# A change to a kernel

A Trainium2 kernel in Tile. Each change is traced through the code before it is run; then its result is given, and at the end why.

## The inputs

From the reference program:

~~~python
D_MODEL = 2048
BATCH = 1
SEQ = 512
DEPTH = 1
N_HEADS_MLA = 8
Q_LORA_RANK = 512
KV_LORA_RANK = 512
QK_NOPE_DIM = 128
QK_ROPE_DIM = 64
QK_HEAD_DIM = QK_NOPE_DIM + QK_ROPE_DIM
V_HEAD_DIM = 128
MLA_WIDTH = N_HEADS_MLA * V_HEAD_DIM
N_HEADS_SB = 8
SB_HEAD_DIM = 128
SB_WIDTH = N_HEADS_SB * SB_HEAD_DIM
D_FF = -(-8 * D_MODEL // (3 * 256)) * 256
D_IN = Q_LORA_RANK + KV_LORA_RANK + QK_ROPE_DIM + 3 * SB_WIDTH + 2 * D_MODEL
Q_BLOCK = 128
ROPE_THETA = 10000.0
EPS = 1e-6
kernel_name = "hybrid_mla_stickbreaking_gated_block"
_drawn_inputs = setup_inputs
def setup_inputs(seed: int = 0) -> dict:
    key = jax.random.key(seed)
    ks = jax.random.split(key, 24)
    f32 = jnp.float32
    def nrm(k, shape, fan_in):
        return jax.random.normal(k, shape, f32) * (fan_in ** -0.5)
    def gain(k, n):
        return 1.0 + 0.02 * jax.random.normal(k, (DEPTH, n), f32)
    x = jax.random.normal(ks[0], (BATCH, SEQ, D_MODEL), f32)
    c = jax.random.normal(ks[1], (BATCH, D_MODEL), f32)
    offset = jax.random.randint(ks[2], (BATCH, 1), 0, 1024, dtype=jnp.int32)
    positions = offset + jnp.arange(SEQ, dtype=jnp.int32)[None, :]
    return {
        "x": x,
        "c": c,
        "positions": positions,
        "w_ada": nrm(ks[3], (DEPTH, D_MODEL, 6 * D_MODEL), D_MODEL),
        "b_ada": 0.02 * jax.random.normal(ks[4], (DEPTH, 6 * D_MODEL), f32),
        "g_norm1": gain(ks[5], D_MODEL),
        "g_norm2": gain(ks[6], D_MODEL),
        "w_in": nrm(ks[7], (DEPTH, D_MODEL, D_IN), D_MODEL),
        "g_q_latent": gain(ks[8], Q_LORA_RANK),
        "g_kv_latent": gain(ks[9], KV_LORA_RANK),
        "w_uq": nrm(ks[10], (DEPTH, Q_LORA_RANK, N_HEADS_MLA * QK_HEAD_DIM), Q_LORA_RANK),
        "w_ukv": nrm(ks[11], (DEPTH, KV_LORA_RANK, N_HEADS_MLA * (QK_NOPE_DIM + V_HEAD_DIM)), KV_LORA_RANK),
        "g_q_head": gain(ks[12], QK_HEAD_DIM),
        "g_k_head": gain(ks[13], QK_HEAD_DIM),
        "w_proj_mla": nrm(ks[14], (DEPTH, MLA_WIDTH, D_MODEL), MLA_WIDTH),
        "w_proj_sb": nrm(ks[15], (DEPTH, SB_WIDTH, D_MODEL), SB_WIDTH),
        "w_out": nrm(ks[16], (DEPTH, D_MODEL, D_MODEL), D_MODEL),
        "w_ffn_in": nrm(ks[17], (DEPTH, D_MODEL, 2 * D_FF), D_MODEL),
        "w_ffn_out": nrm(ks[18], (DEPTH, D_FF, D_MODEL), D_FF),
    }
def setup_inputs(seed=0):
    import zlib
    import numpy as np
    out = dict(_drawn_inputs(seed))
    spreads = {}
    factors = {'g_norm1': 6.739,
     'g_norm2': 4.083,
     'g_q_latent': 8.0,
     'g_kv_latent': 8.0,
     'g_q_head': 8.0,
     'g_k_head': 8.0}
    for name, (base, spread) in spreads.items():
        noise = np.random.default_rng([zlib.crc32(name.encode()), seed]).standard_normal(out[name].shape)
        drawn = base * np.exp(spread * noise) if base else spread * noise
        out[name] = __import__('jax').numpy.asarray(drawn.astype(out[name].dtype))
    for name, factor in factors.items():
        out[name] = (out[name] * factor).astype(out[name].dtype)
    return out
~~~

## The kernel

This version passes the check below. Parts that the changes do not touch are left out, as marked.

~~~python
import math
from contextlib import ExitStack
import numpy as np
import concourse.bass as bass
import concourse.tile as tile
from concourse import mybir
from concourse._compat import with_exitstack
F32 = mybir.dt.float32
F32R = mybir.dt.float32r
BF16 = mybir.dt.bfloat16
I32 = mybir.dt.int32
AF = mybir.ActivationFunctionType
ALU = mybir.AluOpType
P = 128
T = 512
NT = T // P
D = 2048
KD = D // P
LAT = 512
KL = LAT // P
H = 8
DFF = 5632
FT = DFF // P
FG = FT // 4
# ... lines 25 to 61 left out
        self.tc, self.engine, self.on = tc, engine, False
# ... lines 63 to 90 left out
):
    nc = tc.nc
    vec, act, pe = Ordered(tc, nc.vector), Ordered(tc, nc.scalar), Ordered(tc, nc.tensor)
# ... lines 94 to 101 left out
    dp = ctx.enter_context(tc.tile_pool(name="dp", bufs=1, space=bass.MemoryType.DRAM))
    pp = ctx.enter_context(tc.tile_pool(name="pp", bufs=1, space=bass.MemoryType.PSUM))
    uid = [0]
    def nm(s):
        uid[0] += 1
        return f"{s}_{uid[0]}"
    def t2(name, dtype=F32, w=T):
        return tp.tile([P, w], dtype, tag="t2", name=nm(name))
    gpark = [dp.tile([P, T], F32, name=f"gpark_{g}") for g in range(NE + NF)]
    ypark = [dp.tile([P, T], F32, name=f"ypark_{g}") for g in range(H)]
    xpark = [dp.tile([P, T], F32, name=f"xpark_{g}") for g in range(KD)]
    onesw = ep.tile([P, T], F32, name="onesw")
    nc.gpsimd.memset(onesw, 1.0)
    PSB = {"mm": 3, "s": 2, "t": 2, "y": 1}
    def ps(tag, w=T):
# ... lines 117 to 123 left out
    ident = consts[:, 0:P]
# ... lines 125 to 138 left out
    vec.tensor_copy(identb, ident)
# ... lines 140 to 146 left out
    def sync_dma(dst, src):
        tc.keep_in_program_order(nc.sync.dma_start(dst, src))
    def load(src, w=2048):
        raw = rp.tile([P, w], F32, tag="raw", name=nm("raw"))
        sync_dma(raw, src)
        return raw
    def split_w(raw, a, b):
        hi = wp.tile([P, b - a], F32R, tag="whi", name=nm("whi"), bufs=3)
        lo = wp.tile([P, b - a], F32R, tag="wlo", name=nm("wlo"), bufs=3)
        act.copy(hi, raw[:, a:b])
        vec.tensor_tensor(lo, raw[:, a:b], hi.bitcast(F32), ALU.subtract)
        return hi, lo
    def split_t(src, name):
        hi = t2(name + "h", F32R)
        lo = t2(name + "l", F32R)
        act.copy(hi, src)
        vec.tensor_tensor(lo, src, hi.bitcast(F32), ALU.subtract)
# ... lines 164 to 173 left out
    def step(fn, src=None, w=0, a=0, b=0):
        steps.append((fn, src, w, a, b))
    chunk_now = [None, None]
    def fetch(s):
        fn, src, w, a, b = s
        if chunk_now[0] is not src:
            chunk_now[0], chunk_now[1] = src, load(src, w)
# ... lines 181 to 198 left out
    cb = ep.tile([P, D], F32, name="cb")
    cps = []
    ctags = ("mm", "mm", "mm", "s")
    for i in range(D // T):
        cr = t2("crow")[0:1, :]
        nc.scalar.dma_start(cr, c_d[:, i * T:(i + 1) * T])
# ... lines 205 to 210 left out
    def ada_tile(name, j, src):
        ada_part(name, j, src)
# ... lines 213 to 216 left out
    def ada_part(name, j, src):
        raw = load(src)
# ... lines 219 to 227 left out
    for k in range(KD):
        t = t2("xt")
        sync_dma(t, xT[k * P:(k + 1) * P, :])
# ... lines 231 to 241 left out
    def diag_cols(r, c0):
# ... lines 243 to 246 left out
        for part in (rh, rl):
            dg = t2("diag", F32R)
            for t in range(NT):
                vec.tensor_scalar(dg[:, t * P:(t + 1) * P], ident, part[:, t:t + 1], None, ALU.mult)
# ... lines 251 to 255 left out
    def colsum(o, sq, first=True, last=True):
        for t in range(NT):
            pe.matmul(o[:, t:t + 1], sq[:, t * P:(t + 1) * P], ones[:, 0:1],
                             start=first and t == 0, stop=last, skip_group_check=True)
    def rstd_row(o, n, between=None):
# ... lines 261 to 263 left out
        if between:
            between()
# ... lines 266 to 268 left out
        act.copy(r, o)
# ... lines 270 to 285 left out
    def norm_tile(src, rstd, gs, sh, name):
        t = t2("nt")
        vec.scalar_tensor_tensor(t, src, gs, rstd, ALU.mult, ALU.mult)
# ... lines 289 to 322 left out
    vec.on = act.on = True
# ... lines 324 to 333 left out
    for i in range(D // T):
        act.copy(cb[:, i * T:(i + 1) * T], cps[i])
# ... lines 336 to 339 left out
    def between():
        vec.scalar_tensor_tensor(ada["gs1"][:, 0:1], ada["gs1"][:, 0:1], 1.0, col(C_G1), ALU.add, ALU.mult)
        ada_part("sh1", 0, w_ada[0])
    st["rstd1"] = rstd_row(o, D, between)
    vec.tensor_tensor(xt[0], xt[0], st["rstd1"], ALU.mult)
    h = []
    def make_h(k, early=False):
# ... lines 347 to 349 left out
        if not early:
# ... lines 351 to 363 left out
    LTAG = ("t", "t", "s", "s", "mm", "mm", "mm", "y")
# ... lines 365 to 373 left out
    def lat_half():
        st["part"] = []
        for m in range(8):
            t = t2("part")
            (act.copy if m % 2 else vec.tensor_copy)(t, st["lat"][m])
# ... lines 379 to 402 left out
    def gate_mm(g, half, w, start, stop):
        if start:
            gate_part[g] = ps("mm")
        dense(gate_part[g], h, 8, 8 * half, KD, w, start=start, stop=stop)
    def gate_save_half(g):
        t = t2("gpart")
        act.copy(t, gate_part[g])
# ... lines 410 to 441 left out
        vec.on = act.on = False
# ... lines 443 to 459 left out
    def kpe_mm(half, w):
        if half == 0:
            st["kpe"] = ps("mm")
# ... lines 463 to 492 left out
    def kpe_done():
        kr_raw, kpe_sq = rope(st.pop("kpe"), col(C_GKR))
        for j in range(2):
# ... lines 496 to 498 left out
            act.copy(hi[v], kr_raw[v])
            vec.tensor_tensor(x[v], kr_raw[v], hi[v].bitcast(F32), ALU.subtract)
            act.copy(x[z], kr_raw[z])
# ... lines 502 to 507 left out
    def transposes(src, n, pt, i, pr):
        o = ps("t")
        for c in range(n):
            pe.transpose(o[:, c * P:(c + 1) * P], src[:, c * P:(c + 1) * P], ident)
        off = (i - 2 * pr) * P
        ov = o[:, 0:n * P].rearrange("p (c q) -> p c q", q=P)
        for j0 in range(0, n, 2):
# ... lines 515 to 518 left out
            act.copy(hv, ov[:, j0:j1])
# ... lines 520 to 534 left out
    def evac_v(banks):
        out = []
        for b in banks:
            hi, lo = t2("vh", F32R), t2("vl", F32R)
            act.copy(hi, b)
# ... lines 540 to 543 left out
    def gap(n=1):
        for _ in range(n):
# ... lines 546 to 584 left out
    def att_av(hd, pr):
# ... lines 586 to 589 left out
        if pr == 1:
            if hd.key[0] == "a":
                y = t2("y")
                act.copy(y, hd.y)
                nc.scalar.dma_start(ypark[hd.key[1]], y)
            else:
                y_sb[hd.key[1]] = split_t(hd.y, "yb")
            hd.y = None
    def mla_q(hd, w):
        p = ps("mm")
# ... lines 600 to 609 left out
    def mla_k(hd, w):
        p = ps("mm")
# ... lines 612 to 615 left out
    def mla_v(w, b):
        bank = ps("mm")
        for t in (2 * b, 2 * b + 1):
            for kk in range(KL):
                mm3(bank[:, (t % 2) * 256:(t % 2 + 1) * 256], sl(st["ckv"][kk], t * P, (t + 1) * P),
                    sl(w, kk * 256, (kk + 1) * 256), kk == 0, kk == KL - 1)
        return evac_v([bank])[0]
    def mla_rope_q(w):
        p = ps("mm")
        dense(p, st["cq"], KL, 0, KL, w)
        st["rps"] = p
    def mla_rope_fin():
        raw, sq = rope(st.pop("rps"), col(C_GQR))
        qr = []
        for j in range(2):
            q = t2("qr", F32R)
            v, z = halves[j], halves[1 - j]
            act.copy(q[v], raw[v])
# ... lines 634 to 637 left out
    def mla_chunk(w):
        src = w_mla[:, moff[0]:moff[0] + w]
        moff[0] += w
        return src
    src = mla_chunk(512)
    step(mla_rope_q, src, 512, 0, 512)
# ... lines 644 to 646 left out
    def gate_fill(n):
        for _ in range(n):
# ... lines 649 to 651 left out
            if st.get("fhalf", 0) == 0:
# ... lines 653 to 661 left out
    for hh in range(H):
        hd = Head()
        hd.key, hd.j = ("a", hh), hh % 2
# ... lines 665 to 667 left out
        last = hh == H - 1
# ... lines 669 to 671 left out
        else:
            sw = 1024 if last else 1536
        src = mla_chunk(sw)
# ... lines 675 to 679 left out
        step(qk, src, sw, 0, 1024)
# ... lines 681 to 684 left out
        if hd.j == 0:
# ... lines 686 to 688 left out
            step(v_part, src, sw, 1024, 2048)
        elif not last:
            step(mla_rope_q, src, sw, 1024, 1536)
# ... lines 692 to 702 left out
        else:
            gate_fill(1)
            if not last:
# ... lines 706 to 709 left out
    if st.get("fhalf", 0):
# ... lines 711 to 746 left out
    def sb_qk(hd, nme, half, w):
        if half == 0:
            st["sbp"] = ps("mm")
# ... lines 750 to 753 left out
    def sb_v(hd, c, w):
        if c == 0:
            st["vb"] = [ps("mm"), ps("mm")]
        for t in range(NT):
            for kk in range(4):
                k = 4 * c + kk
                mm3(st["vb"][t // 2][:, (t % 2) * 256:(t % 2 + 1) * 256], sl(h[k], t * P, (t + 1) * P),
                    sl(w, kk * 256, (kk + 1) * 256),
# ... lines 762 to 766 left out
    for hp in range(H // 2):
        vt = []
        for j in range(2):
            hd = Head()
            hd.key = ("b", 2 * hp + j)
# ... lines 772 to 791 left out
    def gate_get(g):
        if g in parked and g not in sgt:
            s = t2("sg")
            sync_dma(s, parked[g])
            sgt[g] = s
    y_mla = []
    def y_back(i):
        if i < H:
            y = t2("yl")
            sync_dma(y, ypark[i])
# ... lines 802 to 804 left out
    def merge(b, m, w):
# ... lines 806 to 810 left out
        p = ps("mm")
# ... lines 812 to 834 left out
    def out_half(m, half, w):
        if half == 0:
            st["xr"] = t2("xr")
            sync_dma(st["xr"], xT[m * P:(m + 1) * P, :])
            st["op"] = ps("mm")
# ... lines 840 to 875 left out
    def last_sum(th):
# ... lines 877 to 882 left out
        r = rsqrt_cols(ms, D, 2)
        st["dgh"] = t2("diag")
        for t in range(2):
            vec.tensor_scalar(st["dgh"][:, t * P:(t + 1) * P], ident, r[:, t:t + 1], None, ALU.mult)
    def last_row(th):
        o = ps("y")
        pe.matmul(o[:, 0:256], ones, st.pop("dgh")[:, 0:256], start=True, stop=True)
        act.copy(st["rstd2"][:, half_cols(th)], o[:, 0:256])
# ... lines 891 to 897 left out
        gs, sh = ada["gs2"][:, k:k + 1], ada["sh2"][:, k:k + 1]
        t = x1[k][:, c]
        vec.scalar_tensor_tensor(t, t, gs, st["rstd2"][:, c], ALU.mult, ALU.mult)
        name = ((1, 1), (1, 2), (2, 1), (2, 2))[2 * th + k // 8]
        if name != (2, 1):
            x = t2("x", F32R)
            act.activation(x[:, 0:256], t, AF.Identity, bias=sh)
            vec.scalar_tensor_tensor(x[:, 256:512], t, sh, x[:, 0:256].bitcast(F32), ALU.add, ALU.subtract)
            X[name, k % 8] = x[:, 0:256], x[:, 256:512], x
        act.activation(t, t, AF.Identity, bias=sh)
    def sums(a, b, put):
        lo, hi = slice(0, 256), slice(256, 512)
        s12, s34 = t2("s12"), t2("s34")
        vec.tensor_tensor(s12[:, lo], b[:, hi], a[:, hi], ALU.subtract)
        vec.scalar_tensor_tensor(s12[:, hi], s12[:, lo], -1.0, a[:, lo], ALU.mult, ALU.subtract)
        put(1, split_t(s12, "x12"))
        vec.tensor_tensor(s34[:, lo], a[:, lo], a[:, hi], ALU.subtract)
        vec.scalar_tensor_tensor(s34[:, hi], b[:, lo], -1.0, s12[:, hi], ALU.mult, ALU.subtract)
        put(3, split_t(s34, "x34"))
    def x_sums(j):
        def put(i, pair):
            h_, l_ = pair
            X[i, j] = h_[:, 0:256], l_[:, 0:256]
            X[i + 1, j] = h_[:, 256:512], l_[:, 256:512]
        sums(x1[j], x1[j + 8], put)
        x1[j] = x1[j + 8] = None
    def last_a(w):
        xr = t2("xr")
        sync_dma(xr, xT[LM * P:(LM + 1) * P, :])
        x1.append(xr)
        st["lw"] = [w]
        st["lp"] = [ps("mm"), ps("mm")]
        st["rstd2"] = t2("rstd")
        last_mm(0, range(0, 8))
    def last_b(w):
        st["lw"].append(w)
        ep_cm.__exit__(None, None, None)
        rp_cm.__exit__(None, None, None)
        st["rp2"] = ctx.enter_context(tc.tile_pool(name="rp2", bufs=10, reuse_waits="tile"))
        ffn_begin()
        vec.on = act.on = pe.on = True
        last_mm(0, range(8, 16))
        last_evac(0)
        last_mm(1, range(0, 5))
        last_sum(0)
        last_mm(1, range(5, 10))
        last_row(0)
        last_mm(1, range(10, 16))
        last_evac(1)
        vec.on = act.on = False
        st["lw"] = None
    step(last_a, w_out_f[LM], 2048, 0, 1024)
    step(last_b, w_out_f[LM], 2048, 1024, 2048)
    raws = {}
    BLOCK = {"11": (0, 0), "21": (1, 0), "12": (0, 1), "22": (1, 1),
             "T3": (0, 1)}
    def raw_src(key):
        stage, g, blk, j = key
        kh, col_ = BLOCK[blk]
        if stage == "b":
            q, g = g
            return (w_ff2[g * 4 + 2 * q + col_].rearrange("p (m h x) -> p m h x", m=4, h=2)[:, :, kh], False)
        kp = kh * 4 + j
        if g == 0:
            return w_ff0[kp].rearrange("p (x u c) -> p x u c", u=2, c=P)[:, :, col_], True
        src = w_ff1[(g - 1) * 8 + col_:g * 8:2, :, kp * 256:(kp + 1) * 256]
        return src.rearrange("m p x -> p m x"), False
    def raw_load(key):
        if key in raws:
            return
        r = st["rp2"].tile([P, 1024], F32, tag="raw2", name=nm("raw2"))
        src, km = raw_src(key)
        sync_dma(r.rearrange("p (a b) -> p a b", b=128 if km else 256), src)
        raws[key] = r
    def raw_add(key, onto):
        src, km = raw_src(key)
        nc.gpsimd.dma_start(raws[onto].rearrange("p (a b) -> p a b", b=128 if km else 256), src,
                            accum_op=ALU.add)
    def kmc(key, ap):
        if key[0] == "a" and key[1] == 0:
# ... lines 978 to 1015 stand in the diff
    made = {}
    cur = {"load": 0, "add": 0, "make": 0}
    pieces = []
    def add_piece(args, use):
        pieces.append(args)
        ev.append((len(pieces) - 1, use))
    def add_do(fn):
        ev.append((None, fn))
# ... lines 1024 to 1031 stand in the diff
                    piece_add(*pieces[cur["add"]])
                    cur["add"] += 1
                made[cur["make"]] = piece_make(*pieces[cur["make"]])
                cur["make"] += 1
    def run_ev():
        for i, fn in ev:
            if i is None:
                fn()
            else:
                ahead_to(i, 2, 6)
                fn(made.pop(i))
    def ffn_begin():
        ahead_to(0, 0, 3)
    def prod_mm(bank, hl, w, kk, first, last):
        wh, wl = w
        cs = slice(kk * 512, kk * 512 + 512)
        xh, xl = hl[:2]
        for t in range(2):
            mm3(bank[t], (xh[:, t * P:(t + 1) * P], xl[:, t * P:(t + 1) * P]), (wh[:, cs], wl[:, cs]),
                first, last, skip_group_check=True)
    def tb(*tags):
        return [ps(t) for t in tags]
    def ffn_in_early(g, i):
        G = groups.setdefault(g, {})
        prod = ("E1", "E2")[i]
        for j in range(KD // 4):
            def use(w, j=j):
                if i == j == 0:
                    G["A"] = tb(*(("s", "s"), ("t", "t"))[g % 2])
                for kk in range(2):
                    prod_mm(G["A"], X[PROD[prod][0], 2 * j + kk], w, kk, i == 0 and j == 0 and kk == 0,
                            i == 1 and j == KD // 4 - 1 and kk == 1)
            add_piece(("a", g, prod, j), use)
        def out():
            for t in range(2):
                x = t2(("p1", "s1")[i])
                act.activation(x, G["A"][t], (AF.Copy, AF.Silu)[i])
                if g > 0:
                    nc.gpsimd.dma_start(epark[g, i, t], x)
                else:
                    G[("p1", "s1")[i], t] = x
        add_do(out)
    def ffn_in_group(g, early):
        G = groups.setdefault(g, {})
        n = KD // 4
        def fetch_early(name):
            for t in range(2):
                G[name, t] = t2(name)
                sync_dma(G[name, t], epark[g, ("p1", "s1").index(name), t])
        def product(prod, bank, start, stop):
            def use(w, j):
                if j == 0 and start:
                    G[bank] = tb(*{"A": ("s", "s"), "B": ("t", "t"), "C": ("mm", "mm"), "D": ("mm", "y")}[bank])
                for kk in range(2):
                    prod_mm(G[bank], X[PROD[prod][0], 2 * j + kk], w, kk, start and j == 0 and kk == 0,
                            stop and j == n - 1 and kk == 1)
            for j in range(n):
                add_piece(("a", g, prod, j), lambda w, j=j: use(w, j))
        def both(fn):
            add_do(lambda: [fn(t) for t in range(2)])
        def before_d(t):
            if t == 0:
                G["D"] = tb("mm", "y")
            act.copy(G["D"][t], G["p1", t] if early else G["A"][t])
            if early:
                del G["p1", t]
        def after_p5(t):
            G["z", t] = t2("z")
            act.copy(G["z", t], G["B"][t])
        def after_p6(t):
            if t == 0:
                G["C"] = tb("mm", "mm")
            act.copy(G["C"][t], G["D"][t])
            G["u", t] = t2("u")
            act.copy(G["u", t], G["D"][t])
        def after_p3(t):
            u = G["u", t]
            vec.tensor_tensor(u, u, G["B"][t], ALU.add)
        def after_p7(t):
            z = G["z", t]
            vec.tensor_tensor(z, z, G["C"][t], ALU.add)
        def after_p2(t):
            if early:
                s = G.pop(("s1", t))
            else:
                s = t2("silu")
                act.activation(s, G["A"][t], AF.Silu)
            vec.tensor_tensor(s, s, G.pop(("u", t)), ALU.mult)
            G["a1", t] = s
        def after_p4(t):
            s = t2("silu2")
# ... lines 1123 to 1150 stand in the diff
             for g in range(1, NPRE) for i in range(2) for t in range(2)}
    apark = [dp.tile([P, 7 * T], F32, name=f"apark_{i}") for i in range(2 * FG)]
    yraw = {}
    def pk(i, a, n, part):
        return apark[i].rearrange("p (a h x) -> p a h x", h=2, x=256)[:, a:a + n, part]
    def park(i, a, pair):
        for part, t in enumerate(pair):
            nc.gpsimd.dma_start(pk(i, a, 2, part), t.bitcast(F32).rearrange("p (a x) -> p a x", a=2))
    def back(src, j, o):
        for b in range(2):
            for t in range(2):
                c = j + 2 * b
                pe.matmul(o[:, b * 256 + t * P:b * 256 + (t + 1) * P], src[t][:, c * P:(c + 1) * P], ident,
                          start=b == t == 0, stop=b == t == 1, is_transpose=True, skip_group_check=True)
    def act_back1(g):
        src = [groups[g].pop(("a1", t)) for t in range(2)]
        for j in range(2):
            o = ps(("mm", "y")[j])
            back(src, j, o)
            y = t2("y1")
            act.copy(y, o)
            park(2 * g + j, 0, split_t(y, "y1"))
            yraw[g, j] = y
    def act_back2(g):
        src = [groups[g].pop(("a2", t)) for t in range(2)]
        lo, hi = slice(0, 256), slice(256, 512)
        ss = []
        for j in range(2):
            o = ps(("mm", "y")[j])
            back(src, j, o)
            y2 = t2("y2")
            act.copy(y2, o)
            y1 = yraw.pop((g, j))
            x = t2("x22", F32R)
            act.copy(x[:, 0:256], y2[:, 256:512])
            s12, s34 = t2("s12"), t2("s34")
            vec.tensor_tensor(s12[:, lo], y2[:, hi], y2[:, lo], ALU.subtract)
            vec.scalar_tensor_tensor(s12[:, hi], s12[:, lo], -1.0, y1[:, lo], ALU.mult, ALU.subtract)
            vec.tensor_tensor(s34[:, lo], y1[:, lo], y2[:, lo], ALU.subtract)
            vec.scalar_tensor_tensor(s34[:, hi], y1[:, hi], -1.0, s12[:, hi], ALU.mult, ALU.subtract)
            vec.tensor_tensor(x[:, 256:512], y2[:, 256:512], x[:, 0:256].bitcast(F32), ALU.subtract)
            nc.gpsimd.dma_start(apark[2 * g + j].rearrange("p (a x) -> p a x", x=T)[:, 2], x.bitcast(F32))
            ss.append((s12, s34))
# ... lines 1194 to 1199 stand in the diff
    add_do(first_norms)
    def mark_banks():
        for o in tb("mm", "mm", "mm", "y"):
            pe.matmul(o, onesr, X[(1, 1), 0][2], start=True, stop=True)
    for g in range(0, NPRE, 2):
        for i in range(2):
            ffn_in_early(g, i)
            ffn_in_early(g + 1, i)
    for g in range(FG):
        ffn_in_group(g, g < NPRE)
    def at_product(n, fn):
        i = next(i for i, e in enumerate(ev) if e[0] == n)
        ev.insert(i, (None, fn))
    def second_norms(k):
        norm2(k, 1)
        norm2(k + 8, 1)
        x_sums(k)
    at_product(4, mark_banks)
    at_product(1, lambda: last_sum(1))
    at_product(2, lambda: last_row(1))
# ... lines 1220 to 1311 stand in the diff
            m = 4 * (2 * q + col_) + i
            xres[m] = t2("xo")
            sync_dma(xres[m], xpark[m])
    def out_tile(q, col_, i, rows, tag):
        m = 4 * (2 * q + col_) + i
        o = ps(tag)
# ... lines 1318 to 1324 stand in the diff
        (nc.gpsimd if q == 0 or rows[-1] == 0 else nc.sync).dma_start(outT[m * P:(m + 1) * P, cs], xr[:, cs])
    for ci in range(len(CH)):
        for q in range(2):
            ffn_out_chunk(ci, q)
    run_steps()
    run_ev()
def _km(w):
    k, m = w.shape
    return w.reshape(k // P, P, m // P, P)
def _mmajor(w):
    t = _km(w)
    return np.ascontiguousarray(t.transpose(2, 1, 0, 3)).reshape(w.shape[1] // P, P, -1)
def _pack(inputs):
    a = {k: np.asarray(v) for k, v in inputs.items()}
    f = {}
    f["xT"] = np.ascontiguousarray(a["x"][0].T)
    f["pos"] = np.ascontiguousarray(a["positions"].reshape(1, T))
    colsT = lambda v: v.reshape(-1, P).T
    gq, gk = a["g_q_head"][0], a["g_k_head"][0]
    dup = lambda v: np.concatenate([v, v])[:, None]
    f["cols"] = np.ascontiguousarray(np.concatenate([
        colsT(a["b_ada"][0]), colsT(a["g_norm1"][0]), colsT(a["g_norm2"][0]),
        colsT(a["g_q_latent"][0]), colsT(a["g_kv_latent"][0]),
        gq[:128, None], gk[:128, None], dup(gq[128:]), dup(gk[128:])], axis=1))
    f["consts"] = _consts()
    f["c"] = np.ascontiguousarray(a["c"].reshape(1, D))
    f["w_ada"] = np.ascontiguousarray(a["w_ada"][0].T).reshape(6 * KD, P, D)
    wi = a["w_in"][0]
    lat = _km(wi[:, :8 * P]).reshape(8, 2, P, 8, P)
    f["w_lat"] = np.ascontiguousarray(lat.transpose(0, 2, 1, 3, 4)).reshape(8, P, 2048)
    kpe = wi[:, 1024:1088]
    f["w_kpe"] = _mmajor(np.concatenate([kpe, kpe], axis=1))[0]
    uq = a["w_uq"][0].reshape(LAT, H, 192)
    ukv = a["w_ukv"][0].reshape(LAT, H, 256)
    lin = lambda w: _km(w).transpose(1, 0, 2, 3).reshape(P, -1)
    ropew = [lin(np.concatenate([uq[:, i, 128:], uq[:, i + 1, 128:]], axis=1)) for i in range(0, H, 2)]
    parts = [ropew[0]]
    for hp in range(H // 2):
        h0, h1 = 2 * hp, 2 * hp + 1
        parts += [lin(uq[:, h0, :128]), lin(ukv[:, h0, :128]),
                  lin(np.concatenate([ukv[:, h0, 128:], ukv[:, h1, 128:]], axis=1)),
                  lin(uq[:, h1, :128]), lin(ukv[:, h1, :128])]
        if hp < H // 2 - 1:
            parts.append(ropew[hp + 1])
    f["w_mla"] = np.ascontiguousarray(np.concatenate(parts, axis=1))
    sq, sk, sv = (wi[:, 1088 + i * 1024:1088 + (i + 1) * 1024] for i in range(3))
    sqm, skm = _mmajor(sq), _mmajor(sk)
    parts = []
    for hp in range(H // 2):
        v = lin(sv[:, hp * 256:(hp + 1) * 256])
        parts += [sqm[2 * hp], skm[2 * hp], v[:, :2048], v[:, 2048:], sqm[2 * hp + 1], skm[2 * hp + 1]]
    f["w_sb"] = np.stack(parts)
    f["w_gate"] = _mmajor(wi[:, 4160:])
    pair = lambda w: np.ascontiguousarray(
        _mmajor(w).reshape(8, 2, P, 1024).transpose(0, 2, 1, 3)).reshape(8, P, 2048)
    f["w_pa"] = pair(a["w_proj_mla"][0])
    f["w_pb"] = pair(a["w_proj_sb"][0])
    f["w_out"] = _mmajor(a["w_out"][0])
    fi = _km(a["w_ffn_in"][0])
    idx = np.arange(FT).reshape(FG, 4)
    order = np.stack([idx, idx + FT], axis=2).reshape(FG, 8)
    f0 = fi[:, :, order[0]].reshape(8, 2, P, 8, P)
    f["w_ff0"] = np.ascontiguousarray(f0.transpose(0, 2, 1, 3, 4)).reshape(8, P, 2048)
    f1 = fi[:, :, order[1:].reshape(-1)]
    f["w_ff1"] = np.ascontiguousarray(f1.transpose(2, 1, 0, 3)).reshape(80, P, 2048)
    fo = _km(a["w_ffn_out"][0]).reshape(FG, 4, P, 4, 4, P)
    f["w_ff2"] = np.ascontiguousarray(fo.transpose(0, 3, 2, 4, 1, 5)).reshape(FG * 4, P, 2048)
    return f
_INS = ["xT", "pos", "cols", "consts", "c", "w_ada", "w_lat", "w_kpe", "w_mla", "w_sb",
        "w_gate", "w_pa", "w_pb", "w_out", "w_ff0", "w_ff1", "w_ff2"]
def kernel(**inputs):
    import concourse.bacc as _bacc
    from concourse.bass_utils import run_bass_kernel_spmd as _run
    packed = _pack(inputs)
    nc = _bacc.Bacc("TRN2", target_bir_lowering=False, num_devices=1)
    arrays, args = {}, []
    for name in _INS:
        a = np.ascontiguousarray(packed[name])
        arrays[f"in_{name}_dram"] = a
        args.append(nc.dram_tensor(f"in_{name}_dram", a.shape, mybir.dt.from_np(a.dtype),
                                   kind="ExternalInput").ap())
    args.append(nc.dram_tensor("out_0_dram", (D, T), F32, kind="ExternalOutput").ap())
# ... lines 1407 to 1409 left out
    return np.ascontiguousarray(r.results[0]["out_0_dram"].T)[None]
~~~

## The check

Each version is built for the chip and then run in the instruction-level simulator with its race detector on. The run must end, and the outputs must be finite and agree with the reference within bounds. A version can fail by a data race, a semaphore race, a deadlock, NaN or inf, wrong values, a read of memory that it has not written, or a refusal by the build. The simulator fills memory that was never written with NaN and refuses most reads of bytes that still belong to an earlier tile. Tile gives a tile its slot at its first write; tiles of one tag take their slots in the order in which the code first writes them, while other ready work may be reordered; a deadlock over slots is found when the kernel is built.

## Change 1, to the kernel above

~~~diff
--- before.py
+++ after.py
@@ -978,38 +978,37 @@
             return ap.rearrange("p (k m c) -> p k m c", k=2, m=4)
         return ap.rearrange("p (m k c) -> p k m c", k=2, m=4)
     PROD = {
-        "P1": ((1, 1), "11", None), "P5": (1, "12", "11"), "P7": (3, "T3", None), "P3": (4, "22", None),
-        "P6": (2, "22", "11"), "P2": ((1, 2), "21", None), "P4": ((2, 2), "21", "22"),
-        "E1": ((1, 1), "11", None), "E2": ((1, 2), "21", None),
+        "P1": ((1, 1), (), "11", ("11",), ()),
+        "P5": (1, (("11", "12", "11"),), "11", ("11", "12"), ("12",)),
+        "P6": (2, (("11", "22", "11"),), "11", ("11", "22"), ()),
+        "P3": (4, (), "22", ("22",), ("22",)),
+        "P7": (3, (), "T3", ("T3",), ("T3",)),
+        "P2": ((1, 2), (), "21", ("21",), ()),
+        "P4": ((2, 2), (("21", "21", "11"),), "21", ("21", "11"), ("11", "21")),
+        "E1": ((1, 1), (), "11", ("11",), ("11",)),
+        "E2": ((1, 2), (), "21", ("21",), ("21",)),
+        "E6": (2, (("11", "12", "11"), ("12", "22", "11")), "12", ("11", "12", "22"), ("22",)),
+        "E5": (1, (), "11", ("11",), ("11",)),
+        "E4": ((2, 2), (("21", "21", "12"),), "21", ("21", "12"), ("12", "21")),
+        "K5": (1, (("11", "12", "11"),), "11", ("11", "12"), ()),
+        "K3": (4, (), "22", ("22",), ()),
+        "K7": (3, (("12", "12", "22"),), "12", ("12", "22"), ("12", "22")),
     }
-    INTO = {"a": {"P5": "11", "P6": "11", "P4": "21"}, "b": {"P5": "11", "P6": "22", "P4": "21"}}
-    LAST = {"a": {"P5": ("12",), "P7": ("T3",), "P3": ("22",), "P4": ("11", "21"), "E1": ("11",), "E2": ("21",)},
-            "b": {"P5": ("12",), "P7": ("T3",), "P6": ("11",), "P4": ("21", "22")}}
-    T2_AT = {"a": "11", "b": "22"}
-    def piece_keys(stage, g, prod, j):
-        _, x, y = PROD[prod]
-        if prod == "P4":
-            y = T2_AT[stage]
-        return [(stage, g, b, j) for b in (y, x) if b]
     def piece_add(stage, g, prod, j):
         if prod == "P7":
             raw_add((stage, g, "22", j), (stage, g, "T3", j))
     def piece_make(stage, g, prod, j):
-        _, x, y = PROD[prod]
-        key = (stage, g, x, j)
-        if prod == "P4":
-            y = T2_AT[stage]
-        if y:
-            kd = (stage, g, INTO[stage][prod], j)
-            vec.tensor_tensor(raws[kd], raws[key], raws[stage, g, y, j], ALU.add)
-            key = kd
-        r = raws[key]
+        _, sums_, blk, _, last = PROD[prod]
+        rw = lambda b: raws[stage, g, b, j]
+        for d, x, y in sums_:
+            vec.tensor_tensor(rw(d), rw(x), rw(y), ALU.add)
+        key, r = (stage, g, blk, j), rw(blk)
         hi = wp.tile([P, 1024], F32R, tag="whi", name=nm("whi"), bufs=3)
         lo = wp.tile([P, 1024], F32R, tag="wlo", name=nm("wlo"), bufs=3)
         v4 = lambda t: t.rearrange("p (k m c) -> p k m c", k=2, m=4)
         act.copy(v4(hi), kmc(key, r))
         vec.tensor_tensor(v4(lo), kmc(key, r), v4(hi).bitcast(F32), ALU.subtract)
-        for b in LAST[stage].get(prod, ()):
+        for b in last:
             del raws[stage, g, b, j]
         return hi, lo
     ev = []
@@ -1024,8 +1023,9 @@
     def ahead_to(i, n_make, n_load):
         while cur["load"] < min(i + n_load + 1, len(pieces)) or cur["make"] < min(i + n_make + 1, len(pieces)):
             if cur["load"] <= cur["make"] or cur["load"] < min(i + n_load + 1, len(pieces)):
-                for key in piece_keys(*pieces[cur["load"]]):
-                    raw_load(key)
+                stage, g, prod, j = pieces[cur["load"]]
+                for b in PROD[prod][3]:
+                    raw_load((stage, g, b, j))
                 cur["load"] += 1
             else:
                 while cur["add"] < min(cur["make"] + 4, cur["load"]):
@@ -1123,28 +1123,43 @@
             act.activation(s, G["C"][t], AF.Silu)
             vec.tensor_tensor(s, s, G.pop(("z", t)), ALU.mult)
             G["a2", t] = s
-        if not early:
+        if early:
+            if g > 0:
+                add_do(lambda: fetch_early("p1"))
+            both(before_d)
+            product("E6", "D", False, True)
+            both(after_p6)
+            if g > 0:
+                add_do(lambda: act_back2(g - 1))
+            product("E5", "B", True, False)
+            both(after_p5)
+            product("P7", "C", False, False)
+            both(after_p7)
+            product("P3", "B", False, True)
+            both(after_p3)
+            if g > 0:
+                add_do(lambda: fetch_early("s1"))
+            both(after_p2)
+            product("E4", "C", False, True)
+            both(after_p4)
+        else:
             product("P1", "A", True, False)
-        elif g > 0:
-            add_do(lambda: fetch_early("p1"))
-        if g > 0:
             add_do(lambda: act_back2(g - 1))
-        both(before_d)
-        product("P5", "B", True, False)
-        both(after_p5)
-        product("P6", "D", False, True)
-        both(after_p6)
-        product("P3", "B", False, True)
-        both(after_p3)
-        product("P7", "C", False, False)
-        both(after_p7)
-        if not early:
+            both(before_d)
+            product("P5", "B", True, False)
+            both(after_p5)
+            product("P6", "D", False, True)
+            both(after_p6)
+            product("P3", "B", False, True)
+            both(after_p3)
+            product("P7", "C", False, False)
+            both(after_p7)
+            if g == FG - 1:
+                add_do(lambda: (y_load(0, "P1"), y_load(0, "P5")))
             product("P2", "A", False, True)
-        elif g > 0:
-            add_do(lambda: fetch_early("s1"))
-        both(after_p2)
-        product("P4", "C", False, True)
-        both(after_p4)
+            both(after_p2)
+            product("P4", "C", False, True)
+            both(after_p4)
         add_do(lambda: act_back1(g))
     groups = {}
     epark = {(g, i, t): dp.tile([P, T], F32, name=f"epark_{g}_{i}_{t}")
@@ -1194,6 +1209,21 @@
         for j, (s12, s34) in enumerate(ss):
             park(2 * g + j, 3, split_t(s12, "y12"))
             park(2 * g + j, 5, split_t(s34, "y34"))
+    CH = ((0, 1), (2, 3, 4), (5, 6), (7, 8), (9, 10))
+    NAMES = {"P1": (1, 1), "P5": 1, "P7": 3, "P3": 4, "P6": 2, "P2": (1, 2), "P4": (2, 2)}
+    SLOT = {(1, 1): 0, (1, 2): 1, (2, 2): 2, 1: 3, 2: 4, 3: 5, 4: 6}
+    ORDER = ("P1", "P5", "P6", "P3", "P7", "P2", "P4")
+    BANK = {"P1": "A", "P2": "A", "P5": "B", "P3": "B", "P7": "C", "P4": "C", "P6": "D"}
+    TAGS = {"A": ("s", "s"), "B": ("t", "t"), "C": ("mm", "mm"), "D": ("mm", "y")}
+    Y = {}
+    acc = {}
+    def y_load(ci, prod):
+        c = SLOT[NAMES[prod]]
+        for g in CH[ci]:
+            for j in range(2):
+                t = t2("yb", F32R)
+                sync_dma(t.bitcast(F32), apark[2 * g + j][:, c * T:(c + 1) * T])
+                Y[g, j, prod] = t
     def first_norms():
         for k in range(8):
             norm2(k, 0)
@@ -1220,92 +1250,77 @@
     for k in range(8):
         at_product(3 + k // 2, lambda k=k: norm2(k + 8, 0))
         at_product(7 + 3 * k, lambda k=k: second_norms(k))
-    CH = ((0, 1, 2), (3, 4), (5, 6), (7, 8), (9, 10))
-    NAMES = {"P1": (1, 1), "P5": 1, "P7": 3, "P3": 4, "P6": 2, "P2": (1, 2), "P4": (2, 2)}
-    SLOT = {(1, 1): 0, (1, 2): 1, (2, 2): 2, 1: 3, 2: 4, 3: 5, 4: 6}
-    ORDER = ("P1", "P5", "P7", "P3", "P6", "P2", "P4")
-    BANK = {"P1": "A", "P2": "A", "P5": "B", "P3": "B", "P7": "C", "P4": "C", "P6": "D"}
-    TAGS = {"A": ("s", "s"), "B": ("t", "t"), "C": ("mm", "mm"), "D": ("mm", "y")}
-    Y = {}
-    acc = {}
-    fin = {}
-    def y_load(ci, prod):
-        c = SLOT[NAMES[prod]]
-        for g in CH[ci]:
-            for j in range(2):
-                t = t2("yb", F32R)
-                sync_dma(t.bitcast(F32), apark[2 * g + j][:, c * T:(c + 1) * T])
-                Y[g, j, prod] = t
     def ffn_out_chunk(ci, q):
         B = {}
         gs = CH[ci]
         final = ci == len(CH) - 1
-        def evac(prod):
+        def gather(name, b):
             for t in range(2):
-                bank = B[BANK[prod]][t]
-                if ci == 0:
-                    a = t2("acc")
-                    act.copy(a, bank)
-                    acc[q, prod, t] = a
+                if (q, name, t) in acc:
+                    a = acc[q, name, t]
+                    vec.tensor_tensor(a, a, B[b][t], ALU.add)
                 else:
-                    a = acc[q, prod, t]
-                    vec.tensor_tensor(a, a, bank, ALU.add)
-                if final:
-                    finish(q, prod, t)
+                    a = acc[q, name, t] = t2("acc")
+                    act.copy(a, B[b][t])
+        def seed(b, src):
+            B[b] = tb(*TAGS[b])
+            for t in range(2):
+                act.copy(B[b][t], B[src][t])
+        def after(prod):
+            if prod == "P1":
+                seed("D", "A")
+            if prod == "P5":
+                gather("22", "B")
+            if prod == "P6":
+                seed("C", "D")
+                gather("12", "D")
+            if prod == "P3":
+                gather("12", "B")
+            if prod == "P7":
+                gather("22", "C")
+            if prod == "P2":
+                gather("11", "A")
+            if prod == "P4":
+                gather("21", "C")
+        def between(prod, n):
+            if prod == "P2" and n >= 2:
+                out_tile(q, 1, n - 2, (0, 1), "t")
+            if prod == "P4" and n < 2:
+                out_tile(q, 1, 2 + n, (0, 1), "t")
+            if prod == "P4" and n >= 2:
+                for i in (2 * n - 4, 2 * n - 3):
+                    out_tile(q, 0, i, (0,), "t")
         for prod in ORDER:
-            start = prod in ("P1", "P5", "P7", "P6")
-            if ci == 0 and q == 0:
+            start = prod in ("P1", "P5")
+            if ci == 0 and q == 0 and prod not in ("P1", "P5"):
                 add_do(lambda prod=prod: y_load(0, prod))
+            name = prod if ci else {"P5": "K5", "P3": "K3", "P7": "K7"}.get(prod, prod)
             for gi, g in enumerate(gs):
                 def use(w, prod=prod, gi=gi, g=g, start=start):
                     b = BANK[prod]
                     if gi == 0 and start:
                         B[b] = tb(*TAGS[b])
                     for kk in range(2):
-                        if final and prod == "P2" and gi + kk > 0:
-                            out_tile(q, 1, 2 * gi + kk - 1, (0, 1), ("y", "t", "t")[2 * gi + kk - 1])
-                        if final and prod == "P4":
-                            if gi == kk == 0:
-                                out_tile(q, 1, 3, (0, 1), "y")
-                            else:
-                                out_tile(q, 0, 2 * gi + kk - 1, (0,), ("t", "t", "y")[2 * gi + kk - 1])
-                                if gi == kk == 1:
-                                    out_tile(q, 0, 3, (0,), "t")
+                        if final:
+                            between(prod, 2 * gi + kk)
                         y = Y[g, kk, prod]
                         prod_mm(B[b], (y[:, 0:256], y[:, 256:512]), w, kk, start and gi == 0 and kk == 0,
                                 gi == len(gs) - 1 and kk == 1)
                         if q == 1:
                             del Y[g, kk, prod]
-                add_piece(("b", (q, g), prod, 0), use)
-            add_do(lambda prod=prod: evac(prod))
+                add_piece(("b", (q, g), name, 0), use)
+            if prod == "P1" and ci == q == 0:
+                add_do(lambda: act_back2(FG - 1))
+            add_do(lambda prod=prod: after(prod))
             if final and prod == "P5":
                 add_do(lambda: out_load(q, 1))
-            if final and prod == "P6":
+            if final and prod == "P3":
                 add_do(lambda: out_load(q, 0))
             if final and prod == "P4":
                 for i in range(4):
                     add_do(lambda i=i: out_tile(q, 0, i, (1,), ("s", "t", "s", "t")[i]))
-            if prod == "P1" and ci == q == 0:
-                add_do(lambda: act_back2(FG - 1))
             if q == 1 and ci + 1 < len(CH):
                 add_do(lambda prod=prod: y_load(ci + 1, prod))
-    def finish(q, prod, t):
-        get = lambda n: acc[q, n, t]
-        if prod == "P6":
-            u = get("P6")
-            vec.tensor_tensor(u, u, get("P1"), ALU.add)
-            z = get("P5")
-            vec.tensor_tensor(z, z, get("P7"), ALU.add)
-            vec.tensor_tensor(z, z, u, ALU.add)
-            c12 = get("P3")
-            vec.tensor_tensor(c12, c12, u, ALU.add)
-            fin[q, 2, 2, t], fin[q, 1, 2, t] = z, c12
-            c = get("P4")
-            vec.tensor_tensor(c, c, u, ALU.add)
-        if prod == "P2":
-            fin[q, 1, 1, t] = get("P2")
-        if prod == "P4":
-            fin[q, 2, 1, t] = get("P4")
     xres = {}
     def out_load(q, col_):
         for i in range(4):
@@ -1318,7 +1333,7 @@
         for r in rows:
             for t in range(2):
                 pe.transpose(o[:, (2 * r + t) * P:(2 * r + t + 1) * P],
-                             fin[q, r + 1, col_ + 1, t][:, i * P:(i + 1) * P], ident)
+                             acc[q, f"{r + 1}{col_ + 1}", t][:, i * P:(i + 1) * P], ident)
         xr = xres[m]
         cs = slice(256 * rows[0], 256 * rows[-1] + 256)
         vec.scalar_tensor_tensor(xr[:, cs], o[:, cs], (ngt2 if col_ == 0 else ada["gt2"])[:, m:m + 1], xr[:, cs], ALU.mult, ALU.add)
~~~

### Trace

1. The diff, in order.
- `PROD` becomes (X name, sums, block, loads, deletes), with E4, E5, E6, K3, K5 and K7 added. This touches `raws` (tag raw2, 10 slots).
- `piece_make` and `ahead_to` follow the new table.
- Early groups run E6, E5, P7, P3, E4; other groups keep their order. `act_back2(g - 1)` moves behind `after_p6` when early. The last group issues two `y_load`s before P2.
- `CH` starts with (0, 1), and its definitions move up.
- The output stage seeds D and C by `act.copy` and gathers into four `acc` names. `out_tile` reads `acc`, mostly through tag "t".

2. Is the early weight algebra intact? E6 does `rw("11") = 12 + 11` = T1, then `rw("12") = 22 + 11` = T2, and makes block "12" with X 2. E5 makes "11" = T1 with X 1. E4 does 21 = 21 + 12 = B21 + T2. P7 loads block 12 as "T3" and adds 22 by the accumulating DMA; P3 uses plain 22. These match the removed T1, T2, T3 and T4. The non-early rows give the same sums and deletions as the removed `INTO` and `LAST["a"]`.

3. Can `raw_load` skip a key that a later make deletes? P3 j=0 needs 22, which E6 j=0 deletes. They lie 12 pieces apart, while loads run 6 ahead and makes 2 ahead, so the deletion comes first and 22 is fetched again. Key 12 stays from E6 to E4, since only E4's `("12", "21")` removes it. Key 11 stays until E5. E1 deletes its 11 well before E6: the pair order E1, E1, E2, E2 leaves at least 12 pieces between. No KeyError follows.

4. Do ten raw2 slots deadlock? Number an early group's E6 pieces 0 to 3. Their loads take 12 tiles: four each of 11, 12 and 22. A 22 is released by its own make. At the twelfth load, 11 tiles have been allocated, so two makes (j=0, 1) must be finished. Those need only tiles loaded for j=0 and j=1. Make 1 needs the whi slot of piece -2, thus that matmul, which needs nothing from the blocked load. `fetch_early("p1")`, queued on sync after these loads, is needed only by the matmul of piece 0. The s1 fetch is queued at piece -5, before load 2, with about 8 tiles live. No cycle appears.

5. Other trips: E5 loads nothing. At P7 j=0, four 12s, at most two 11s and one T3 are live. At E4 j=0 there are four 12s, about two 22s and one 21. In the output stage, the first chunk holds 11, 12 and 22 for two groups plus a 21, 7 tiles. A three-group chunk holds at most about 9. Ten suffice.

6. PSUM banks in an early group: `before_d` takes mm and y; `after_p6` takes two mm, making three. `act_back2` then asks for mm and y, which D gives up after its reads in `after_p6`. C keeps its two until `after_p4`. B has both t banks from E5 to P3. The limits 3, 2, 2, 1 hold.

7. Early evacuation: C and u get U = P1 + P6. z copies B while it holds only P5, because P3 comes later. `after_p7` adds C, giving z = P5 + U + P7. `after_p3` adds B = P5 + P3 to u. C ends as U + P7 + P4. Expanding with s1 = A22-A21, s2 = -s1-A11, s3 = A11-A21, s4 = -A12-s2 gives -c12 for u, -c22 for z and c21 for C, as before.

8. Seeding by ScalarE before matmuls without `start`: the Trainium skill's PSUM page says such writes leave has_written alone, and the matmul adds only where the bit is set. Is it set for the new D and C seeds of the output stage? `mark_banks` writes all of mm, mm, mm, y. Later `back` clears on its first transpose, then its four fp32 transposes cover columns 0 to 511 and set them again. `prod_mm` writes 512 columns. The half-width `last_row(1)` is inserted at piece 2, before the marking at piece 4. New `out_tile`s use only "t" and "s", whose banks reopen with `start=True` at P5 and P1. The removed "y" use would have been the hazard.

9. Output sums per chunk: D is seeded from A = P1, then P6 gives U. C is seeded from U. "22" gathers P5, then U + P7; "12" gathers U, then P5 + P3; "11" gathers P1 + P2; "21" gathers U + P7 + P4. The first gather of each name copies, later ones add, by `in acc`. A is untouched between P1 and P2. This equals the removed `finish` results, and the names f"{r + 1}{col_ + 1}" fit. The `ngt2` sign choice stays valid, since the parked activations carry the minus.

10. K names, chunk 0: K5 makes 11 = T1 and keeps 12; P6 makes 11 = T2 and keeps 22; K3 uses 22; K7 makes 12 = 12 + 22 = T3 and deletes both; P4 adds 11 = T2 to 21. `Y` is keyed by `prod`, not `name`, so no lookup misses.

11. `Y` producers: P1 and P5 for groups 0 and 1 are loaded in group 10, long after those `park`s; DRAM tiles are tracked. The other five are loaded at their product. Later chunks load during q=1, before the next use. Chunk 4 holds group 10, whose `act_back2` runs after P1 of chunk 0.

12. t2 slots: the bufs line is left out. Output peak: 42 Y tiles in a three-group chunk plus 16 acc, 58. Stage a already holds 56 X tiles plus yraw, a2, u and the sums, over 66, so 58 grows nothing. The 8 early Y tiles arrive after 40 X tiles have had their last use.

13. Final chunk, n = 0 to 3: P2 at n=2, 3 emits col 1 tiles 0, 1; P4 at n=0, 1 emits 2, 3; n=2 and 3 emit col 0 row 0 tiles 0, 1 and 2, 3. "12" and "22" are final after P7, "11" after P2, "21" before the row 1 tiles. `out_load` precedes each. B was gathered after P3, so both t banks are free at P2.

14. Weighing: no step ended in a fault. The riskiest new access is the non-`start` matmul onto seeded mm and y banks in the output stage, closed by `mark_banks` and the full-width `back`. Next is the twelve-tile load burst in ten slots, closed by the 22s that the makes release. The left-out t2 capacity leaves some doubt. The forecast is a pass.

Verdict before the run: it passes the check (chance of passing: 84 in 100).

### Result

The version passed the check. It also gave the right result on a Trainium2 chip.

## Why change 1 passed

A near version deadlocked:

~~~text
DeadlockException: Deadlock detected!
Tile raw2_2060_11620 (needed by I-11621, InstDMACopy from kernel.py::148) is waiting for a slot of tag 'raw2' of pool 'rp2' (bufs=10); all of that tag's slots are held by raw2_2035_11525, raw2_2036_11527, raw2_2037_11529, raw2_2040_11547, raw2_2041_11549, raw2_2042_11551, raw2_2054_11596, raw2_2055_11598, raw2_2056_11600, raw2_2059_11618.
If the tiles on a line above must be live at the same time, raise bufs= for their tag or give some of them another tag.
  line 1422, in kernel: with tile.TileContext(nc) as tc:
~~~

From that version to this one:

~~~diff
--- before.py
+++ after.py
@@ -988,5 +988,5 @@
         "E1": ((1, 1), (), "11", ("11",), ("11",)),
         "E2": ((1, 2), (), "21", ("21",), ("21",)),
-        "E6": (2, (("11", "12", "11"), ("12", "22", "11")), "12", ("11", "12", "22"), ()),
+        "E6": (2, (("11", "12", "11"), ("12", "22", "11")), "12", ("11", "12", "22"), ("22",)),
         "E5": (1, (), "11", ("11",), ("11",)),
         "E4": ((2, 2), (("21", "21", "12"),), "21", ("21", "12"), ("12", "21")),
@@ -1310,4 +1310,6 @@
                             del Y[g, kk, prod]
                 add_piece(("b", (q, g), name, 0), use)
+            if prod == "P1" and ci == q == 0:
+                add_do(lambda: act_back2(FG - 1))
             add_do(lambda prod=prod: after(prod))
             if final and prod == "P5":
@@ -1318,6 +1320,4 @@
                 for i in range(4):
                     add_do(lambda i=i: out_tile(q, 0, i, (1,), ("s", "t", "s", "t")[i]))
-            if prod == "P1" and ci == q == 0:
-                add_do(lambda: act_back2(FG - 1))
             if q == 1 and ci + 1 < len(CH):
                 add_do(lambda prod=prod: y_load(ci + 1, prod))
~~~

The easiest break is tag `raw2`: the early groups now open with `E6`, which loads "11", "12" and "22" for each of four pieces, 12 tiles against `bufs=10`. The passing row ends in `("22",)`, so `piece_make` drops that key. The 22 tile's last reader is then the `E6` sum, and `P3` loads a fresh one. Two finished makes free the two slots needed for the twelfth tile.

The near row ended in `()`. All 22s lived until `P3`, the 11s until `E5` and the 12s until `E4`, so no `E6` make freed anything. Its message fits: ten holders, numbered as three runs of three plus `raw2_2059_11618`, with `raw2_2060_11620` waiting. That is likely the "12" load of the fourth `E6` piece, the eleventh tile. The rule, a slot held until its tile's last access, comes from Tile and the message.

The other differing lines put `act_back2(FG - 1)` before `after("P1")`, so its "mm" and "y" banks come before D takes the only "y" bank. The message does not concern them, and that move alone is not run.

In PSUM, seeding D and C relies on set has_written bits. `mark_banks` and the full-width fp32 transposes of `back` set them, by the Trainium skill's PSUM page.

The trace in hindsight. The forecast was right. Step 4 decided it: "closed by the 22s that the makes release", in step 14's words, is what the near version lacked.
Step 5 is false in three counts. "at most two 11s": the T3 load at j=0 comes after makes through the fourth `E6` piece, so four 11s, four 12s and one T3, 9 tiles. "about two 22s": four at the first `E4` load, again 9. "plus a 21, 7 tiles": the second 21 is loaded before `K7` deletes anything, so 8. All stay within ten.
Step 4's "about 8 tiles live" at the s1 fetch is also low. By then loads have run through `E6` piece 1 and makes through piece -3, so two 12s and two 21s of the earlier group and six `E6` tiles are live, which is 10. No make that frees a slot for the `E6` loads waits on that fetch, so its conclusion stands.
Step 12 rested on the left-out t2 capacity; the pass settles that doubt. The chip run also supports step 8's seeding.

To carry over. When a product order is changed so that one piece loads several raw tiles, count that tag's tiles through the whole burst against its bufs, crediting only those whose last reader is a make that can already run.
